# A change to a kernel

A Trainium2 kernel in Tile. Each change is traced through the code before it is run; then its result is given, and at the end why.

## The inputs

From the reference program:

~~~python
D_MODEL = 2048
BATCH = 1
SEQ = 256
DEPTH = 1
HEAD_DIM = 128
BRANCH_WIDTH = D_MODEL // 2
N_BRANCH = 3
PLE_DIM = 256
NORM_EPS = 1e-6
LRU_BLOCK = 64
LRU_BLOCKS = BRANCH_WIDTH // LRU_BLOCK
CONV_WIDTH = 4
LRU_C = 8.0
NSA_HEADS = BRANCH_WIDTH // HEAD_DIM
NSA_KV_HEADS = 2
NSA_GROUP = NSA_HEADS // NSA_KV_HEADS
NSA_KV_WIDTH = NSA_KV_HEADS * HEAD_DIM
CMP_BLOCK = 32
CMP_STRIDE = 16
CMP_HIDDEN = 256
SEL_BLOCK = 64
SEL_TOPK = 16
WINDOW = 512
NSA_Q_BLOCK = 32
FOX_HEADS = BRANCH_WIDTH // HEAD_DIM
FOX_Q_BLOCK = 128
FORGET_BIAS = 3.0
N_IN = sum(size for _, size in IN_SPLITS)
kernel_name = 'hybrid_rglru_nsa_fox_block'
~~~

The reference program's inputs, by name, type and shape:

~~~text
x: float32 [1, 256, 2048]
p: float32 [1, 1, 256, 256]
ln_gain: float32 [1, 2048]
w_in: float32 [1, 2048, 15904]
b_in: float32 [1, 15904]
conv_w: float32 [1, 4, 1024]
conv_b: float32 [1, 1024]
lru_wa: float32 [1, 16, 64, 64]
lru_ba: float32 [1, 1024]
lru_wx: float32 [1, 16, 64, 64]
lru_bx: float32 [1, 1024]
lru_lambda: float32 [1, 1024]
cmp_w1: float32 [1, 2, 4096, 256]
cmp_w2: float32 [1, 2, 256, 128]
cmp_pos: float32 [1, 2, 32, 128]
nsa_q_gain: float32 [1, 128]
nsa_k_gain: float32 [1, 128]
fox_q_gain: float32 [1, 128]
fox_k_gain: float32 [1, 128]
w_branch: float32 [1, 3, 1024, 2048]
w_out: float32 [1, 2048, 2048]
w_ple: float32 [1, 256, 2048]
ple_gain: float32 [1, 2048]
w_ple_gate: float32 [1, 2048, 2048]
~~~

## The kernel

This version passes the check below. Parts that the changes do not touch are left out, as marked.

~~~python
from collections import deque
from contextlib import ExitStack
import numpy as np
import concourse.bass as bass
import concourse.tile as tile
from concourse import mybir
from concourse._compat import with_exitstack
F32 = mybir.dt.float32
R32 = mybir.dt.float32r
AF = mybir.ActivationFunctionType
OP = mybir.AluOpType
AX = mybir.AxisListType
P = 128
D = 2048
S = 256
# ... lines 16 to 25 left out
KT = D // P
KW = 528
OFF = {}
# ... lines 29 to 37 left out
for _name, _n in (("ln_gain", 16), ("conv_w", 32), ("conv_b", 8), ("ba", 8), ("bx", 8), ("lam", 8),
                  ("nq", 1), ("nk", 1), ("fq", 1), ("fk", 1), ("pos", 64), ("lru_x", 8), ("cmp", 4),
                  ("lru_gate", 8), ("nsa_gate", 8), ("fox_gate", 8), ("merge", 48), ("ple", 16)):
# ... lines 41 to 50 left out
ROWS = [
    ("kk", 0, [("k_slc", 0, 256), ("k_win", 0, 256)]),
    ("vs", 0, [("v_slc", 0, 256), ("bgate", 0, 16)]),
    ("vs", 1, [("v_win", 0, 256), ("bgate", 16, 8), ("fox_f", 0, 8)]),
# ... lines 55 to 60 stand in the diff
    def item(kind, key, ks, n, src, rows=2, needs=(), starts=(), **more):
        return [dict(kind=kind, key=key, k=i, nk=rows, n=n, src=src, first=i == 0, last=i + rows == ks,
                     starts=starts if i == 0 else (),
                     needs=needs(i) if callable(needs) else needs if i == 0 else (), **more)
                for i in range(0, ks, rows)]
# ... lines 66 to 94 stand in the diff
        out += item("proj", c, 8, 512, ("w_branch", b, [(512 * j, 512)]),
                    needs=lambda k, b=b: (f"ysplit{b}{k // 2}",))
        if c == 3:
            out += cols("fox_gate", 0) + cols("fox_gate", 1)
    for j in range(4):
        out += item("out", j, KT, 512, ("w_out", None, [(512 * j, 512)]), needs=lambda k: (f"mt{k // 4}",))
    for c0, n in ((0, 512), (512, 512), (1024, 512), (1536, 256), (1792, 128), (1920, 128)):
        out += item("gate", (c0, n), KT, n, ("w_ple_gate", None, [(c0, n)]), rows=1024 // n,
                    needs=lambda k: (f"ht{k // 4}",))
    at = 0
# ... lines 105 to 108 left out
class Side:
    def __init__(self, banks, most):
        self.pending = deque()
        self.active = []
        self.urgent = []
# ... lines 114 to 119 stand in the diff
    def urge(self, name, gen):
# ... lines 121 to 128 stand in the diff
            for task in list(group):
                try:
                    moved |= bool(next(task[1]))
                except StopIteration:
                    self.done.add(task[0])
                    group.remove(task)
                    moved = True
        return moved or bool(self.pending and len(self.active) < self.most)
    def bank(self):
        while not self.free:
            yield False
        return self.free.pop(0)
    def pair(self):
        while True:
            for b in (0, 2):
                if b in self.free and b + 1 in self.free:
                    self.free.remove(b)
                    self.free.remove(b + 1)
# ... lines 147 to 153 stand in the diff
@with_exitstack
def block_kernel(ctx: ExitStack, tc: tile.TileContext, io):
    nc = tc.nc
    V, A, T, G = nc.vector, nc.scalar, nc.tensor, nc.gpsimd
    pool = lambda name, bufs=1, **k: ctx.enter_context(tc.tile_pool(name=name, bufs=bufs, **k))
# ... lines 159 to 168 stand in the diff
    uid = [0]
    def nm(s):
        uid[0] += 1
        return f"{s}_{uid[0]}"
    def big(shape, dt=F32, name="b8"):
        return k8.tile(shape, dt, tag="k8", name=nm("k8_" + name))
    def mid(shape, dt=F32, name="b4"):
        return k4.tile(shape, dt, tag="k4", name=nm("k4_" + name))
    def two(shape, dt=F32, name="b2"):
        return k2.tile(shape, dt, tag="k2", name=nm("k2_" + name))
    def one(shape, dt=F32, name="b1"):
        return k1.tile(shape, dt, tag="k1", name=nm("k1_" + name))
    def sml(shape, dt=F32, name="s"):
        return sp.tile(shape, dt, tag="sp", name=nm("sp_" + name))
# ... lines 183 to 185 left out
    pairs = [pp.tile([P, 2, 512], F32, name=f"pair{i}") for i in range(2)]
    def bk(b):
# ... lines 188 to 194 stand in the diff
            V.tensor_tensor(lo, src, f(hi), op=OP.subtract)
        else:
            A.activation(hi, src, AF.Copy, scale=scale)
            V.scalar_tensor_tensor(lo, src, scale, f(hi), op0=OP.mult, op1=OP.subtract)
    def mm3(out, lh, ll, rh, rl, start, stop):
        T.matmul(out, lh, rh, start=start, stop=False)
        T.matmul(out, lh, rl, start=False, stop=False)
        T.matmul(out, ll, rh, start=False, stop=stop)
    halves, total = plan()
    cuts = [h for h in halves if h["kind"] != "cmp"]
    for i, h in enumerate(halves):
        h["at"] = i
    for i, h in enumerate(cuts):
        h["nth"] = i
    wsrc = io["w"]
    assert total == wsrc.shape[0]
    def issue(h):
        m = h["nk"] * h["n"]
        raw = wp.tile([P, 1024], F32, tag="raw", bufs=RAW, name=nm("raw"))
        h["raw"] = raw
        nc.sync.dma_start(raw[:, :m], bass.AP(tensor=wsrc.tensor, offset=wsrc.offset + h["off"],
                                              ap=[[m, P], [1, m]]))
    def cut(h):
        m = h["nk"] * h["n"]
        wh = wp.tile([P, 1024], R32, tag="wh", bufs=3, name=nm("wh"))
        wl = wp.tile([P, 1024], R32, tag="wl", bufs=3, name=nm("wl"))
        split(wh[:, :m], wl[:, :m], h["raw"][:, :m])
        h["wh"] = wh[:, :m].rearrange("p (k n) -> p k n", n=h["n"])
        h["wl"] = wl[:, :m].rearrange("p (k n) -> p k n", n=h["n"])
    turn = [0]
    def by_rows(h, x):
# ... lines 226 to 229 left out
        for k in range(h["nk"]):
            hi, lo = x(h["k"] + k)
# ... lines 232 to 236 left out
    def by_cols(h, x):
        if h["first"]:
            turn[0] ^= 1
        nct = h["n"] // P
        out = [mains[2 * turn[0] + c // 2][:, (c % 2) * S:(c % 2 + 1) * S] for c in range(nct)]
        for k in range(h["nk"]):
            hi, lo = x(h["k"] + k)
            a, z = h["first"] and k == 0, h["last"] and k == h["nk"] - 1
            for c in range(nct):
                cs = slice(c * P, (c + 1) * P)
                mm3(out[c], h["wh"][:, k, cs], h["wl"][:, k, cs], hi, lo, a and c % 2 == 0, z and c % 2 == min(1, nct - 1))
        return out
    def banks_of(h):
        nct = h["n"] // P
        return [(mains[2 * turn[0] + q][:, :min(2, nct - 2 * q) * S], 2 * q, min(2, nct - 2 * q))
                for q in range((nct + 1) // 2)]
# ... lines 253 to 274 stand in the diff
    tri = mask2[:, 1, :]
    cmask = cst[:, CST["cmask"]:CST["cmask"] + 32].rearrange("p (t c) -> p t c", t=2)
    def vcol(name, i=0):
        return vec[:, VEC[name] + i:VEC[name] + i + 1]
    e_dram = dp.tile([P, KT, S], F32, name="e_dram")
    c_dram = dp.tile([8, S], F32, name="c_dram")
    half_n = cp.tile([P, 8], F32, name="half_n")
    ones = cp.tile([P, P], F32, name="ones")
    V.memset(half_n, -0.5)
    V.memset(ones, 1.0)
    def rsqrt(out, ss, n):
        V.tensor_scalar(out, ss, 1.0 / n, EPS, op0=OP.mult, op1=OP.add)
        rows, m = out.shape[0], out.shape[1]
        G.tensor_tensor(out, out, half_n[:rows, :m], op=OP.pow)
    def softplus(out, x, n):
        a, b, c, d = (sml([P, n], name="spl") for _ in range(4))
        V.scalar_tensor_tensor(a, x, -1.0, x, op0=OP.mult, op1=OP.max)
        A.activation(a, a, AF.Exp, scale=-1.0)
        V.tensor_scalar(b, a, 2.0, None, op0=OP.add)
        V.reciprocal(b, b)
        V.tensor_tensor(a, a, b, op=OP.mult)
        V.tensor_tensor(b, a, a, op=OP.mult)
        V.tensor_scalar(c, b, 1.0 / 17, None, op0=OP.mult)
        for m in (15, 13, 11, 9, 7, 5, 3):
            V.scalar_tensor_tensor(c, c, 1.0 / m, b, op0=OP.add, op1=OP.mult)
# ... lines 300 to 318 stand in the diff
        rsqrt(r, bk(b)[:, :4], D)
# ... lines 320 to 326 stand in the diff
        V.tensor_copy(out, bk(b)[:, S:])
        side.back(b)
        st[name] = out
    hn = [(big([P, 8, S], R32, name="hnh"), big([P, 8, S], R32, name="hnl")) for _ in range(2)]
# ... lines 331 to 333 left out
    gqf = cp.tile([P, 1], F32, name="gqf")
    bg = cp.tile([P, NT, 24], F32, name="bg")
# ... lines 336 to 354 stand in the diff
        nl = sml([P, 8], name="nl")
        V.tensor_scalar(nl, vec[:, VEC["lam"]:VEC["lam"] + 8], -1.0, None, op0=OP.mult)
        softplus(spc, nl, 8)
        V.tensor_scalar(spn, spc, -8.0, None, op0=OP.mult)
        V.tensor_scalar(spc, spc, 8.0, None, op0=OP.mult)
        V.tensor_scalar(gqn, vcol("nq"), SCALE, None, op0=OP.mult)
        V.tensor_scalar(gqf, vcol("fq"), SCALE, None, op0=OP.mult)
        yield True
    def ple_chunk(h):
        j = h["key"]
        if j == 0:
            st["e"] = [big([P, 8, S], name="e") for _ in range(2)]
        for ap, c, m in banks_of(h):
            k = 4 * (j % 2) + c
# ... lines 369 to 375 stand in the diff
            if k % 2:
                yield True
        for i in range(2):
            G.dma_start(e_dram[:, 8 * i:8 * i + 8, :], e[i])
        yield True
    def silu_cols(dst, k0, out, name):
# ... lines 382 to 393 stand in the diff
        wd = mid([P, 2, 2, P], name="wd")
        G.dma_start(wd, io["wd"][:, 2 * i:2 * i + 2])
        for c in range(2):
            ct = 2 * i + c
            V.tensor_scalar(uc[:, c, :], u[:, ct, :], vcol("conv_w", 4 * ct + 3), vcol("conv_b", ct),
                            op0=OP.mult, op1=OP.add)
            for s in (1, 2, 3):
                V.scalar_tensor_tensor(uc[:, c, s:], u[:, ct, :S - s], vcol("conv_w", 4 * ct + 3 - s),
                                       uc[:, c, s:], op0=OP.mult, op1=OP.add)
            yield True
        split(uch, ucl, uc)
        yield True
# ... lines 406 to 413 stand in the diff
                    uch[:, c, :], ucl[:, c, :], True, True)
        yield True
        rec, inp, th = (two([P, 2, S], name="lru") for _ in range(3))
        for c in range(2):
            ct = 2 * i + c
            A.activation(rec[:, c, :], bk(b + c)[:, :S], AF.Sigmoid, bias=vcol("ba", ct))
            A.activation(inp[:, c, :], bk(b + c)[:, S:], AF.Sigmoid, bias=vcol("bx", ct))
        side.back(b, b + 1)
        yield True
        for c in range(2):
            ct = 2 * i + c
            A.activation(th[:, c, :], rec[:, c, :], AF.Tanh, scale=spc[:, ct:ct + 1])
        for c in range(2):
            ct = 2 * i + c
            A.activation(rec[:, c, :], rec[:, c, :], AF.Exp, scale=spn[:, ct:ct + 1])
        V.tensor_tensor(inp, inp, uc, op=OP.mult)
        yield True
        A.activation(uc, rec, AF.Square)
        V.scalar_tensor_tensor(th, uc, 1.0, th, op0=OP.add, op1=OP.mult)
        yield True
        A.activation(th, th, AF.Sqrt)
        V.tensor_tensor(th, th, inp, op=OP.mult)
        yield True
        for c in range(2):
# ... lines 438 to 444 stand in the diff
            src = z[:, 2 * kv:2 * kv + 2, :]
            win = bass.AP(tensor=src.tensor, offset=src.offset,
                          ap=[list(src.ap[0]), [1, NR], [S, 2], [16, NCMP]])
            pos = vec[:, VEC["pos"] + NR * kv:VEC["pos"] + NR * (kv + 1)]
            V.tensor_tensor(x.rearrange("p r (g i) -> p r g i", g=2), win,
                            pos[:, :, None, None].to_broadcast([P, NR, 2, NCMP]), op=OP.add)
            st["xs"].append(x)
            yield True
    def cmp_end():
        b = st["cmpb"]
        hp = bk(b)[:, :4 * 32].rearrange("p (q i) -> p q i", q=4)[:, :, :30]
        hid, sg = (one([P, 4, 30], name="hid") for _ in range(2))
# ... lines 457 to 463 stand in the diff
            for q in range(2):
                T.matmul(bk(b)[:NCMP, 256 + g * P:256 + (g + 1) * P], hid[:, 2 + q, g * NCMP:(g + 1) * NCMP],
                         w2[:, 1, q, :], start=q == 0, stop=q == 1)
        yield True
        split(vch, vcl, bk(b)[:NCMP, 256:512].rearrange("p (g d) -> p g d", g=2))
        ss, kc = sml([P, 1], name="kcs"), one([P, P], name="kc")
        A.activation(kc[:30, :], bk(b)[:30, 128:256], AF.Square, accum_out=ss[:30, :])
# ... lines 471 to 477 stand in the diff
        yield from side.wait("kk")
        split(st["kh"][:, :, 256:271], st["kl"][:, :, 256:271], src, vcol("nk"))
        side.back(b)
        yield True
    def norm_rows(z, n, dst):
        m = n // P
        ss = sml([P, NT, m], name="nss")
        for t in range(NT):
            junk = two([P, m, P], name="junk")
            A.activation(junk.rearrange("p h d -> p (h d)"), z[t], AF.Square)
            V.tensor_reduce(ss[:, t, :], junk, axis=AX.X, op=OP.add)
# ... lines 489 to 492 left out
        for t in range(NT):
            V.tensor_tensor(dst(t), z[t].rearrange("p (h d) -> p h d", h=m),
                            ss[:, t, :, None].to_broadcast([P, m, P]), op=OP.mult)
        yield True
    def kk_task(z):
        zn = [two([P, 4, P], name="zn") for _ in range(NT)]
# ... lines 499 to 504 stand in the diff
            yield True
            for g in range(2):
                src = bk(b)[:, g * S:(g + 1) * S].rearrange("p (t k) -> p t k", t=2)
                def to(x):
                    return bass.AP(tensor=x.tensor, offset=x.offset + g * KW + sw * P,
                                   ap=[list(x.ap[0]), [272, 2], [1, P]])
                split(to(st["kh"]), to(st["kl"]), src, vcol("nk"))
            side.back(b)
            yield True
    def nsa_task(g, pr, t):
        yield from side.wait(f"q{g}", "kks", "cmpend", "vec")
# ... lines 516 to 521 stand in the diff
        yield True
# ... lines 523 to 529 stand in the diff
                mm3(bk(b + 1)[:, :256], qh[:, a, :], ql[:, a, :], kh[:, g, 272:KW], kl[:, g, 272:KW], True, True)
        def views(p):
            return [bass.AP(tensor=p.tensor, offset=p.offset + w * P, ap=[list(p.ap[0]), [272, t + 1], [1, P]])
                    for w in range(2)]
        def soft(b, p, m, s):
            V.tensor_tensor_reduce(p[:, 256:272], bk(b)[:, 256:272], cmask[:, t, :], -1.0, FLOOR,
                                   OP.add, OP.min, m[:, 0:1])
            for w, pv in enumerate(views(p)):
# ... lines 538 to 543 left out
            A.activation(p[:, 256:272], p[:, 256:272], AF.Exp, bias=m[:, 0:1], scale=-1.0, accum_out=s[:, 0:1])
            for w, pv in enumerate(views(p)):
                A.activation(pv, pv, AF.Exp, bias=m[:, 1 + w:2 + w], scale=-1.0, accum_out=s[:, 1 + w:2 + w])
        def weigh(p, s, h):
# ... lines 548 to 551 left out
            for w, pv in enumerate(views(p)):
                V.tensor_scalar(pv, pv, s[:, 1 + w:2 + w], None, op0=OP.mult)
        ps = []
        for a in range(2):
            b = yield from (side.pair() if t else side.bank())
            scores(b, a)
            yield True
            p = k2.tile([P, KW], F32, tag="prob", bufs=PROB, name=nm("prob"))
            m, s = sml([P, 3], name="m"), sml([P, 3], name="sm")
            soft(b, p, m, s)
            side.back(*([b, b + 1] if t else [b]))
# ... lines 563 to 569 stand in the diff
            for i, c in enumerate((0, 128, 272, 400)[:nb]):
                T.transpose(bk(b)[:, i * P:(i + 1) * P], ps[a][:, c:c + P], ident)
# ... lines 572 to 584 stand in the diff
            rh = pth[:, i].rearrange("p a q -> p (a q)")
            rl = ptl[:, i].rearrange("p a q -> p (a q)")
            mm3(out, vh[:, sw, blk, g, :], vl[:, sw, blk, g, :], rh, rl, i == 0, False)
# ... lines 588 to 594 stand in the diff
        yield True
    def forget_task():
        yield from side.wait("vec")
# ... lines 598 to 604 stand in the diff
        yield True
# ... lines 606 to 612 stand in the diff
        V.tensor_scalar(cq.rearrange("p t h -> p (t h)"), bk(b)[:, :16], -1.0, None, op0=OP.mult)
        side.back(b)
        yield True
    def fox_task(h):
# ... lines 617 to 622 stand in the diff
        for i, x in enumerate((fq, fk)):
            for t in range(NT):
                T.transpose(bk(b)[:, i * S + t * P:i * S + (t + 1) * P], x[:, h, t, :], ident)
        yield True
        qh, ql, kh, kl = (one([P, S], R32, name="fx") for _ in range(4))
# ... lines 628 to 634 stand in the diff
        bias = two([P, 3 * P], name="fbias")
        V.scalar_tensor_tensor(bias[:, :P], nck[:, :P], cq[:, 0, h:h + 1], tri, op0=OP.add, op1=OP.add)
        V.scalar_tensor_tensor(bias[:, P:], nck, cq[:, 1, h:h + 1],
                               mask2.rearrange("p b k -> p (b k)"), op0=OP.add, op1=OP.add)
        yield True
        p = two([P, 3 * P], name="fprob")
        m, s = sml([P, 2], name="fm"), sml([P, 2], name="fs")
        cols = (slice(0, P), slice(P, 3 * P))
        for t in range(NT):
            V.tensor_tensor_reduce(p[:, cols[t]], bk(b)[:, cols[t]], bias[:, cols[t]], -1.0, FLOOR,
                                   OP.add, OP.min, m[:, t:t + 1])
            A.activation(p[:, cols[t]], p[:, cols[t]], AF.Exp, bias=m[:, t:t + 1], scale=-1.0, accum_out=s[:, t:t + 1])
# ... lines 647 to 650 left out
        for t in range(NT):
# ... lines 652 to 658 stand in the diff
        yield True
# ... lines 660 to 666 stand in the diff
        yield True
        A.activation(fq[:, h].rearrange("p t d -> p (t d)"), bk(b)[:, :S], AF.Copy)
        side.back(b)
# ... lines 670 to 675 stand in the diff
            if gate is not None:
                V.tensor_tensor(s, s, gate[:, i:i + 2, :], op=OP.mult)
            split(yh[:, i:i + 2, :], yl[:, i:i + 2, :], s)
            side.done.add(f"{name}{i // 2}")
            yield True
    def start(name):
        if name == "ysplit0":
            st["ys"] = (big([P, 8, S], R32, name="yh"), big([P, 8, S], R32, name="yl"))
            side.urge(name, y_split(name, st["yl"], [f"lru{q}" for q in range(4)]))
            for hh in range(8):
                side.add(f"fox{hh}", fox_task(hh))
        elif name == "ysplit1":
# ... lines 688 to 694 stand in the diff
            split(hi[:, k:k + 2, :], lo[:, k:k + 2, :], src[j // 2][:, k:k + 2, :], scale)
            yield True
    def rows_chunk(h, out):
        what, c, n, bias = h["what"], h["key"], h["n"], st["bias"]
        if what == "fox_v":
            if c == 0:
                st["fv"] = big([P, 8, NT, P], name="fv")
            for t in range(NT):
                V.tensor_tensor(st["fv"][:, 4 * c:4 * c + 4, t, :], out[t].rearrange("p (h d) -> p h d", h=4),
                                bias.rearrange("p (h d) -> p h d", h=4), op=OP.add)
            side.done.add(f"fv{c}")
            return
        z = [two([P, 512], name="z") for _ in range(NT)]
        for t in range(NT):
            V.tensor_tensor(z[t][:, :n], out[t], bias[:, :n], op=OP.add)
        if what == "kk":
# ... lines 711 to 716 left out
        elif what == "vs":
# ... lines 718 to 720 left out
            for t in range(NT):
                split(st["vh"][:, c, t], st["vl"][:, c, t], z[t][:, :256].rearrange("p (g d) -> p g d", g=2))
                b = bg[:, t, 16 * c:16 + 8 * c]
                A.activation(b, z[t][:, 256:272 - 8 * c], AF.Tanh, scale=0.5)
# ... lines 725 to 729 left out
        elif what == "nsa_q":
            if c == 0:
                st["qn"] = big([P, 8, NT, P], name="qn")
# ... lines 733 to 736 left out
        else:
            key = "fq" if what == "fox_q" else "fk"
# ... lines 739 to 773 stand in the diff
    def proj_chunk(h):
        b, j = divmod(h["key"], 4)
        if b == 0 and j == 0:
            st["merged"] = [big([P, 8, S], name="merged") for _ in range(2)]
        for ap, c, _ in banks_of(h):
# ... lines 779 to 786 left out
        if b == 2:
            if j == 0:
                st["mt"] = [(big([P, 8, S], R32, name="mth"), big([P, 8, S], R32, name="mtl")) for _ in range(2)]
            side.urge(f"mt{j}", split_cols(f"mt{j}", st["mt"], st["merged"], j, 0.5))
    def out_chunk(h):
        j = h["key"]
        if j == 0:
            st["h"] = [big([P, 8, S], name="h") for _ in range(2)]
            st["ht"] = [(big([P, 8, S], R32, name="hth"), big([P, 8, S], R32, name="htl")) for _ in range(2)]
        for ap, c, m in banks_of(h):
# ... lines 797 to 799 left out
        side.urge(f"ht{j}", split_cols(f"ht{j}", st["ht"], st["h"], j))
    def gate_chunk(h):
        c0, n = h["key"]
        for ap, c, m in banks_of(h):
            k = c0 // P + c
            s = two([P, 2 * S], name="fin")[:, :m * S]
            A.activation(s, ap, AF.Tanh, scale=0.5)
            V.scalar_tensor_tensor(s, s, 1.0, st["ec"][:, c:c + m, :].rearrange("p a s -> p (a s)"),
                                   op0=OP.add, op1=OP.mult)
            V.tensor_tensor(s, s, st["h"][k // 8][:, k % 8:k % 8 + m, :].rearrange("p a s -> p (a s)"), op=OP.add)
# ... lines 810 to 816 stand in the diff
        elif h["kind"] == "out":
            st["xc"] = mid([P, 4, S], name="xc")
            G.dma_start(st["xc"], io["xT"][:, 4 * h["key"]:4 * h["key"] + 4])
        elif h["kind"] == "gate":
# ... lines 821 to 828 stand in the diff
                assert n < 2000, name
# ... lines 830 to 853 stand in the diff
        if kind == "ple":
            by_cols(h, lambda k: (pTh[:, k, :], pTl[:, k, :]))
        elif kind == "cols":
            out = by_cols(h, halves_of(hn))
        elif kind == "rows":
            out = by_rows(h, halves_of(hn))
        elif kind == "proj":
            by_cols(h, lambda k: (st["ys"][0][:, k, :], st["ys"][1][:, k, :]))
        elif kind == "out":
            by_cols(h, halves_of(st["mt"]))
        elif kind == "gate":
            by_cols(h, halves_of(st["ht"]))
        else:
            kv = h["key"]
            if h["first"] and kv == 0:
                while not side.free:
                    side.tick()
                st["cmpb"] = side.free.pop()
            raw = h["raw"].rearrange("p (k n) -> p k n", n=HID)
            for k in range(h["nk"]):
                for q in range(2):
                    T.matmul(bk(st["cmpb"])[:, (2 * kv + q) * 32:(2 * kv + q) * 32 + 30],
                             raw[:, k, q * P:(q + 1) * P], st["xs"][kv][:, h["k"] + k, :],
                             start=h["first"] and k == 0 and kv == 0 and q == 0,
                             stop=h["last"] and k == h["nk"] - 1 and kv == 1 and q == 1)
            if h["last"] and kv == 1:
                side.add("cmpend", cmp_end())
# ... lines 881 to 886 stand in the diff
                rows_chunk(h, out)
            elif kind == "proj":
                proj_chunk(h)
            elif kind == "out":
# ... lines 891 to 896 stand in the diff
    while side.tick():
# ... lines 898 to 904 stand in the diff
        name, i, seg = h["src"]
        w = arrays[name] if i is None else arrays[name][i]
        rows = slice(h["k"] * P, (h["k"] + h["nk"]) * P)
        w = np.concatenate([w[rows, a:a + m] for a, m in seg], axis=1)
        parts.append(w.reshape(h["nk"], P, h["n"]).transpose(1, 0, 2).ravel())
    return np.concatenate(parts)
# ... lines 911 to 920 left out
def kernel(x, p, ln_gain, w_in, b_in, conv_w, conv_b, lru_wa, lru_ba, lru_wx, lru_bx, lru_lambda,
# ... lines 922 to 927 left out
    bias = lambda nm, n: col(a(b_in)[OFF[nm]:OFF[nm] + n])
# ... lines 929 to 933 left out
    vec = np.concatenate([
# ... lines 935 to 941 left out
    ], axis=1)
# ... lines 943 to 956 left out
    io = {k[3:]: nc.dram_tensor(k, v.shape, F32, kind="ExternalInput").ap() for k, v in arrays.items()}
    io["out"] = nc.dram_tensor("out_0", (P, KT, S), F32, kind="ExternalOutput").ap()
# ... lines 959 to 962 left out
~~~

## The check

Each version is built for the chip and then run in the instruction-level simulator with its race detector on. The run must end, and the outputs must be finite and agree with the reference within bounds. A version can fail by a data race, a semaphore race, a deadlock, NaN or inf, wrong values, a read of memory that it has not written, or a refusal by the build. The simulator fills memory that was never written with NaN and refuses most reads of bytes that still belong to an earlier tile. Tile gives a tile its slot at its first write; tiles of one tag take their slots in the order in which the code first writes them, while other ready work may be reordered; a deadlock over slots is found when the kernel is built.

## Change 1, to the kernel above

~~~diff
--- before.py
+++ after.py
@@ -55,6 +55,10 @@
     ("nsa_q", 0, [("nsa_q", 0, 512)]),
     ("nsa_q", 1, [("nsa_q", 512, 512)]),
 ] + [(nm, c, [(nm, 512 * c, 512)]) for c in range(2) for nm in ("fox_q", "fox_k", "fox_v")]
+LAG = 2
+def lag():
+    for _ in range(LAG):
+        yield True
 def segments(cols):
     return [(OFF[nm] + a, n) for nm, a, n in cols]
 def plan():
@@ -66,29 +70,25 @@
     def cols(what, c, starts=(), parts=None):
         parts = parts or [(what, 512 * c, 512)]
         return item("cols", c, KT, 512, ("w_in", None, segments(parts)), what=what, starts=starts)
-    out = []
+    def rows(first, last):
+        for r in range(first, last):
+            what, c, parts = ROWS[r]
+            yield item("rows", c, KT, sum(m for _, _, m in parts), ("w_in", None, segments(parts)), what=what,
+                       boff=sum(m for _, _, ps in ROWS[:r] for _, _, m in ps))
+    out = cols("cmp", 0, parts=[("k_cmp", 0, 256), ("v_cmp", 0, 256)]) + cols("lru_x", 0) + cols("lru_x", 1)
+    base = cols("lru_gate", 0) + cols("lru_gate", 1)
+    for r in rows(0, 3):
+        base += r
     for j in range(4):
-        out += item("ple", j, 2, 512, ("w_ple", None, [(512 * j, 512)]))
-    out += cols("cmp", 0, parts=[("k_cmp", 0, 256), ("v_cmp", 0, 256)])
-    lru = [h for what in ("lru_x", "lru_gate") for c in range(2) for h in cols(what, c)]
+        base += item("ple", j, 2, 512, ("w_ple", None, [(512 * j, 512)]))
     cmp = [h for kv in range(2) for h in item("cmp", kv, NR, HID, ("cmp_w1", kv, [(0, HID)]), rows=4,
                                               needs=("cmpx",))]
-    out += lru[:4]
-    lru = lru[4:]
-    while lru:
-        out += lru[:2] if len(lru) <= 2 * len(cmp) else lru[:1]
-        lru = lru[2:] if len(lru) <= 2 * len(cmp) else lru[1:]
-        out += cmp[:1]
-        cmp = cmp[1:]
-    out += cmp
-    boff = 0
-    for what, c, parts in ROWS:
-        seg = segments(parts)
-        n = sum(m for _, m in seg)
-        out += item("rows", c, KT, n, ("w_in", None, seg), what=what, boff=boff)
-        boff += n
-        if what == "nsa_q":
-            out += cols("nsa_gate", c)
+    for i in range(0, len(base), 2):
+        out += base[i:i + 2] + cmp[i // 2:i // 2 + 1]
+    for c, r in enumerate(rows(3, 5)):
+        out += r + cols("nsa_gate", c)
+    for r in rows(5, len(ROWS)):
+        out += r
     for c in range(12):
         b, j = divmod(c, 4)
         out += cols("merge", c, starts=(f"ysplit{b}",) if j == 0 else ())
@@ -114,6 +114,7 @@
         self.most = most
         self.free = list(banks)
         self.used = []
+        self.now = 0
         self.done = set()
     def add(self, name, gen):
         self.pending.append((name, gen))
@@ -121,8 +122,9 @@
         self.urgent.append((name, gen))
     def tick(self):
         moved = bool(self.used)
-        self.free = sorted(self.free + self.used)
-        self.used = []
+        self.now += 1
+        self.free = sorted(self.free + [b for t, b in self.used if t <= self.now])
+        self.used = [(t, b) for t, b in self.used if t > self.now]
         while len(self.active) < self.most and self.pending:
             self.active.append(self.pending.popleft())
         for group in (self.urgent, self.active):
@@ -147,7 +149,7 @@
                     return b
             yield False
     def back(self, *banks):
-        self.used += banks
+        self.used += [(self.now + LAG, b) for b in banks]
     def wait(self, *names):
         while not all(n in self.done for n in names):
             yield False
@@ -159,10 +161,10 @@
     cp = pool("cp")
     wp = pool("wp")
     k8 = pool("k8", 11)
-    k4 = pool("k4", 4)
+    k4 = pool("k4", 5)
     k2 = pool("k2", 9)
-    k1 = pool("k1", 10)
-    sp = pool("sp", 12)
+    k1 = pool("k1", 15)
+    sp = pool("sp", 6)
     pp = pool("pp", 1, space=bass.MemoryType.PSUM)
     dp = pool("dp", 1, space=bass.MemoryType.DRAM)
     ctx.enter_context(tc.manual_schedule())
@@ -188,7 +190,7 @@
         return pairs[b // 2][:, b % 2, :]
     def bk2(b):
         return pairs[b // 2]
-    side = Side(range(4), 2)
+    side = Side(range(4), 3)
     def split(hi, lo, src, scale=None):
         if scale is None:
             A.activation(hi, src, AF.Copy)
@@ -253,22 +255,17 @@
     def halves_of(pairs_):
         return lambda k: (pairs_[k // 8][0][:, k % 8, :], pairs_[k // 8][1][:, k % 8, :])
     st = {}
-    pT = two([P, 2, S], name="pT")
     xT = [big([P, 8, S], name="xT") for _ in range(2)]
     cst = cp.tile([P, N_CST], F32, name="cst")
     vec = cp.tile([P, N_VEC], F32, name="vec")
     w2 = cp.tile([P, 2, 2, P], F32, name="w2")
-    nc.sync.dma_start(pT, io["pT"])
+    def x_pair(i):
+        return xT[i // 4][:, 2 * (i % 4):2 * (i % 4) + 2, :]
     A.dma_start(vec, io["vec"])
+    for i in range(LOADS):
+        nc.sync.dma_start(x_pair(i), io["xT"][:, 2 * i:2 * i + 2])
+        issue(halves[i])
     A.dma_start(cst, io["cst"])
-    issue(halves[0])
-    nc.sync.dma_start(xT[0][:, :4, :], io["xT"][:, :4])
-    nc.sync.dma_start(xT[0][:, 4:, :], io["xT"][:, 4:8])
-    issue(halves[1])
-    nc.sync.dma_start(xT[1][:, :4, :], io["xT"][:, 8:12])
-    nc.sync.dma_start(xT[1][:, 4:, :], io["xT"][:, 12:])
-    for i in range(2, LOADS):
-        issue(halves[i])
     G.dma_start(w2, io["w2"])
     ident = cst[:, CST["ident"]:CST["ident"] + 128]
     mask2 = cst[:, CST["mask"]:CST["mask"] + 256].rearrange("p (b k) -> p b k", b=2)
@@ -300,19 +297,19 @@
         V.scalar_tensor_tensor(c, c, 1.0, a, op0=OP.add, op1=OP.mult)
         V.tensor_scalar(d, x, 0.0, None, op0=OP.max)
         V.scalar_tensor_tensor(out, c, 2.0, d, op0=OP.mult, op1=OP.add)
-    def row_scales(name, tiles):
-        parts = []
-        for x in tiles:
-            sq = big([P, 8, S], name="sq")
-            q = one([P, S], name="sqs")
+    def squares(x, acc, first):
+        if first:
+            A.activation(acc, x, AF.Square)
+        else:
+            sq = two([P, 2, S], name="sq")
             A.activation(sq, x, AF.Square)
-            V.tensor_reduce(q, sq.rearrange("p k s -> p s k"), axis=AX.X, op=OP.add)
-            parts.append(q)
-            yield True
+            V.tensor_tensor(acc, acc, sq, op=OP.add)
+    def row_scales(name, acc):
         b = yield from side.bank()
+        yield from lag()
         for t in range(NT):
-            for i, q in enumerate(parts):
-                T.matmul(bk(b)[:, 2 * t:2 * t + 2], q[:, t * P:(t + 1) * P], ones[:, :2],
+            for i in range(2):
+                T.matmul(bk(b)[:, 2 * t:2 * t + 2], acc[:, i, t * P:(t + 1) * P], ones[:, :2],
                          start=i == 0, stop=i == 1)
         yield True
         r = sml([P, 4], name="rsc")
@@ -320,7 +317,7 @@
         dg = one([P, S], name="dg")
         for t in range(NT):
             V.tensor_scalar(dg[:, t * P:(t + 1) * P], ident, r[:, 2 * t:2 * t + 1], None, op0=OP.mult)
-        yield True
+        yield from lag()
         T.matmul(bk(b)[:, S:], ones, dg, start=True, stop=True)
         yield True
         out = one([P, S], name="rs")
@@ -336,19 +333,17 @@
     ff = cp.tile([P, NT, 8], F32, name="ff")
     cq = cp.tile([P, NT, 8], F32, name="cq")
     vch, vcl = (cp.tile([NCMP, 2, P], R32, name=n) for n in ("vch", "vcl"))
-    pTh, pTl = two([P, 2, S], R32, name="pTh"), two([P, 2, S], R32, name="pTl")
-    def hn_task():
-        yield from row_scales("rs", xT)
-        for k in range(KT):
-            x = xT[k // 8][:, k % 8, :]
-            A.activation(x, x, AF.Copy, scale=vcol("ln_gain", k))
-        yield True
-        for k in range(0, KT, 2):
-            ks = slice(k % 8, k % 8 + 2)
-            x = xT[k // 8][:, ks, :]
-            V.tensor_tensor(x, x, st["rs"][:, None, :].to_broadcast([P, 2, S]), op=OP.mult)
-            split(hn[k // 8][0][:, ks, :], hn[k // 8][1][:, ks, :], x)
-            yield True
+    xacc = two([P, 2, S], name="xacc")
+    def hn_first(i):
+        hi, lo = (t[:, 2 * (i % 4):2 * (i % 4) + 2, :] for t in hn[i // 4])
+        for k in range(2):
+            split(hi[:, k, :], lo[:, k, :], x_pair(i)[:, k, :], vcol("ln_gain", 2 * i + k))
+    def hn_again(i):
+        hi, lo = (t[:, 2 * (i % 4):2 * (i % 4) + 2, :] for t in hn[i // 4])
+        x = x_pair(i)
+        for k in range(2):
+            V.scalar_tensor_tensor(x[:, k, :], x[:, k, :], vcol("ln_gain", 2 * i + k), st["rs"], op0=OP.mult, op1=OP.mult)
+        split(hi, lo, x)
     def vec_task():
         a = VEC["lru_gate"]
         V.tensor_scalar(vec[:, a:], vec[:, a:], 0.5, None, op0=OP.mult)
@@ -369,7 +364,11 @@
             A.activation(st["e"][j // 2][:, k:k + m, :].rearrange("p a s -> p (a s)"), ap, AF.Copy)
     def ple_task():
         e = st["e"]
-        yield from row_scales("ers", e)
+        acc = two([P, 2, S], name="eacc")
+        for k in range(0, KT, 2):
+            squares(e[k // 8][:, k % 8:k % 8 + 2, :], acc, k == 0)
+            yield True
+        yield from row_scales("ers", acc)
         for k in range(KT):
             x = e[k // 8][:, k % 8, :]
             V.scalar_tensor_tensor(x, x, vcol("ple", k), st["ers"], op0=OP.mult, op1=OP.mult)
@@ -382,12 +381,15 @@
         for c, ps in enumerate(out):
             hb = vcol(name, k0 + c)
             t = one([P, S], name="th")
+            x = dst[:, k0 + c, :]
             A.activation(t, ps, AF.Tanh, bias=hb, scale=0.5)
-            x = dst[:, k0 + c, :]
-            V.tensor_scalar(x, ps, 0.5, hb, op0=OP.mult, op1=OP.add)
+            A.activation(x, ps, AF.Identity, bias=hb, scale=0.5)
             V.scalar_tensor_tensor(x, t, 1.0, x, op0=OP.add, op1=OP.mult)
+            if c % 2:
+                yield True
     def lru_task(i):
-        yield from side.wait("vec")
+        yield from side.wait("vec", "lru_x0", "lru_x1", f"gl{i // 2}")
+        yield True
         u, g = st["u"], st["gl"]
         uc, ucl = two([P, 2, S], name="uc"), two([P, 2, S], R32, name="ucl")
         uch = two([P, 2, S], R32, name="uch")
@@ -406,8 +408,8 @@
         wds = mid([P, 2, 2, 2, P], R32, name="wds")
         wdh, wdl = wds[:, 0], wds[:, 1]
         split(wdh, wdl, wd)
-        yield True
         b = yield from side.pair()
+        yield from lag()
         for c in range(2):
             for q in range(2):
                 mm3(bk(b + c)[:, q * S:(q + 1) * S], wdh[:, c, q, :], wdl[:, c, q, :],
@@ -438,7 +440,18 @@
             V.tensor_tensor_scan(inp[:, c, :], rec[:, c, :], th[:, c, :], 0.0, op0=OP.mult, op1=OP.add)
         V.tensor_tensor(st["yl"][:, 2 * i:2 * i + 2, :], inp, g[:, 2 * i:2 * i + 2, :], op=OP.mult)
         yield True
-    def cmp_task(z):
+    def unscaled(banks, dst, name, k0):
+        yield from side.wait("rs", "vec")
+        for ap, c, m in banks:
+            x = dst[:, c:c + m, :]
+            V.tensor_tensor(x, ap.rearrange("p (a s) -> p a s", s=S),
+                            st["rs"][:, None, :].to_broadcast([P, m, S]), op=OP.mult)
+            for i in range(c, c + m):
+                A.activation(dst[:, i, :], dst[:, i, :], AF.Identity, bias=vcol(name, k0 + i))
+            yield True
+    def cmp_task(banks):
+        z = mid([P, 4, S], name="zc")
+        yield from unscaled(banks, z, "cmp", 0)
         st["xs"] = []
         for kv in range(2):
             x = mid([P, NR, 2 * NCMP], name="xs")
@@ -457,7 +470,7 @@
         A.activation(sg, hp, AF.Tanh, scale=0.5)
         V.tensor_scalar(sg, sg, 1.0, 0.5, op0=OP.add, op1=OP.mult)
         V.tensor_tensor(hid, hp, sg, op=OP.mult)
-        yield True
+        yield from lag()
         for q in range(2):
             T.matmul(bk(b)[:30, 128:256], hid[:, q, :], w2[:, 0, q, :], start=q == 0, stop=q == 1)
         for g in range(2):
@@ -471,7 +484,7 @@
         rsqrt(ss[:30, :], ss[:30, :], HD)
         yield True
         V.tensor_scalar(kc[:30, :], bk(b)[:30, 128:256], ss[:30, :], None, op0=OP.mult)
-        yield True
+        yield from lag()
         T.transpose(bk(b)[:, :30], kc[:30, :], ident[:30, :30])
         yield True
         src = bk(b)[:, :30].rearrange("p (g i) -> p g i", g=2)
@@ -499,6 +512,7 @@
         yield from norm_rows(z, 512, lambda t: zn[t])
         for sw in range(2):
             b = yield from side.bank()
+            yield True
             for g in range(2):
                 for t in range(NT):
                     T.transpose(bk(b)[:, g * S + t * P:g * S + (t + 1) * P], zn[t][:, 2 * sw + g, :], ident)
@@ -516,6 +530,7 @@
         heads = [4 * g + 2 * pr, 4 * g + 2 * pr + 1]
         qn, kh, kl, vh, vl = st["qn"], st["kh"], st["kl"], st["vh"], st["vl"]
         nb = 2 * (t + 1)
+        yield True
         b = yield from side.bank()
         for a in range(2):
             T.transpose(bk(b)[:, a * P:(a + 1) * P], qn[:, heads[a], t, :], ident)
@@ -523,7 +538,7 @@
         qh, ql = one([P, 2, P], R32, name="qh"), one([P, 2, P], R32, name="ql")
         split(qh, ql, bk(b)[:, :S].rearrange("p (a q) -> p a q", a=2), gqn)
         side.back(b)
-        yield True
+        yield from lag()
         def scores(b, a):
             mm3(bk(b)[:, :272], qh[:, a, :], ql[:, a, :], kh[:, g, :272], kl[:, g, :272], True, True)
             if t:
@@ -563,7 +578,7 @@
             yield True
             weigh(p, s, heads[a])
             ps.append(p)
-        yield True
+        yield from lag()
         pth, ptl = mid([P, 4, 2, P], R32, name="pth"), mid([P, 4, 2, P], R32, name="ptl")
         for a in range(2):
             b = yield from side.bank()
@@ -572,13 +587,14 @@
             yield True
             split(pth[:, :nb, a, :], ptl[:, :nb, a, :], bk(b)[:, :nb * P].rearrange("p (i q) -> p i q", i=nb))
             side.back(b)
+        yield True
         b = yield from side.bank()
         for a in range(2):
             T.transpose(bk(b)[:16, 256 + a * P:256 + (a + 1) * P], ps[a][:, 256:272], ident)
         yield True
         pch, pcl = one([16, 2, P], R32, name="pch"), one([16, 2, P], R32, name="pcl")
         split(pch, pcl, bk(b)[:16, 256:512].rearrange("p (a q) -> p a q", a=2))
-        yield True
+        yield from lag()
         out = bk(b)[:, :S]
         for i in range(nb):
             blk, sw = divmod(i, 2)
@@ -588,7 +604,7 @@
         mm3(out, vch[:, g, :], vcl[:, g, :], pch[:NCMP].rearrange("p a q -> p (a q)"),
             pcl[:NCMP].rearrange("p a q -> p (a q)"), False, True)
         yield True
-        yield from side.wait(f"gaten{g}")
+        yield from side.wait(f"gn{g}")
         V.tensor_tensor(qn[:, heads[0]:heads[0] + 2, t, :], out.rearrange("p (a q) -> p a q", a=2),
                         st["gn"][:, heads[0]:heads[0] + 2, t * P:(t + 1) * P], op=OP.mult)
         side.back(b)
@@ -598,7 +614,7 @@
         x, lf = sml([P, 2 * 8], name="nf"), sml([P, 2 * 8], name="lf")
         V.tensor_scalar(x, ff.rearrange("p t h -> p (t h)"), -1.0, None, op0=OP.mult)
         softplus(lf, x, 16)
-        yield True
+        yield from lag()
         b = yield from side.bank()
         for t in range(NT):
             T.transpose(bk(b)[:8, t * P:(t + 1) * P], lf[:, 8 * t:8 * t + 8], ident)
@@ -606,7 +622,7 @@
         c = one([8, S], name="csum")
         V.tensor_tensor_scan(c, ones[:8, 0:1].to_broadcast([8, S]), bk(b)[:8, :S], 0.0, op0=OP.mult, op1=OP.add)
         G.dma_start(c_dram, c)
-        yield True
+        yield from lag()
         for t in range(NT):
             T.transpose(bk(b)[:, t * 8:(t + 1) * 8], c[:, t * P:(t + 1) * P], ident[:8, :8])
         yield True
@@ -617,6 +633,7 @@
         c = h // 4
         yield from side.wait(f"fq{c}", f"fk{c}", f"fv{c}", "forget", "vec")
         fq, fk, fv = st["fq"], st["fk"], st["fv"]
+        yield True
         nck = one([P, S], name="nck")
         G.dma_start(nck, bass.AP(tensor=c_dram.tensor, offset=c_dram.offset + h * S, ap=[[0, P], [1, S]]))
         b = yield from side.bank()
@@ -628,7 +645,7 @@
         split(qh, ql, bk(b)[:, :S], gqf)
         split(kh, kl, bk(b)[:, S:], vcol("fk"))
         side.back(b)
-        yield True
+        yield from lag()
         b = yield from side.bank()
         mm3(bk(b)[:, :P], qh[:, :P], ql[:, :P], kh[:, :P], kl[:, :P], True, True)
         mm3(bk(b)[:, P:P + S], qh[:, P:], ql[:, P:], kh, kl, True, True)
@@ -652,7 +669,7 @@
             V.tensor_scalar(p[:, cols[t]], p[:, cols[t]], s[:, t:t + 1], None, op0=OP.mult)
         vh, vl = (one([P, S], R32, name="fx") for _ in range(2))
         split(vh, vl, fv[:, h].rearrange("p t d -> p (t d)"))
-        yield True
+        yield from lag()
         b = yield from side.bank()
         for i in range(3):
             T.transpose(bk(b)[:, i * P:(i + 1) * P], p[:, i * P:(i + 1) * P], ident)
@@ -660,7 +677,7 @@
         pth, ptl = two([P, 3 * P], R32, name="fpth"), two([P, 3 * P], R32, name="fptl")
         split(pth, ptl, bk(b)[:, :3 * P])
         side.back(b)
-        yield True
+        yield from lag()
         b = yield from side.bank()
         mm3(bk(b)[:, :S], vh[:, :P], vl[:, :P], pth[:, :S], ptl[:, :S], True, False)
         mm3(bk(b)[:, P:S], vh[:, P:], vl[:, P:], pth[:, S:], ptl[:, S:], False, True)
@@ -670,6 +687,7 @@
         yield True
     def y_split(name, src, names, gate=None):
         yield from side.wait(*names)
+        yield True
         yh, yl = st["ys"]
         for i in range(0, 8, 2):
             s = src[:, i:i + 2, :]
@@ -688,7 +706,7 @@
             side.urge(name, y_split(name, st["qn"].rearrange("p h t q -> p h (t q)"), NSA))
         else:
             side.urge(name, y_split(name, st["fq"].rearrange("p h t q -> p h (t q)"),
-                                    [f"fox{q}" for q in range(8)], st["gf"]))
+                                    [f"fox{q}" for q in range(8)] + ["gf0", "gf1"], st["gf"]))
     def split_cols(name, dst, src, j, scale=None):
         hi, lo = dst[j // 2]
         for k in (4 * (j % 2), 4 * (j % 2) + 2):
@@ -739,35 +757,29 @@
             if c == 0:
                 st[key] = big([P, 8, NT, P], name=key)
             side.add(f"{key}{c}", norm_rows(z, 512, lambda t: st[key][:, 4 * c:4 * c + 4, t, :]))
+    def read_by(name, gen):
+        side.urge(name, gen)
+        reader[turn[0]] = name
     def cols_chunk(h, out):
         what, c = h["what"], h["key"]
         if what == "cmp":
-            z = mid([P, 4, S], name="zc")
-            for i, ps in enumerate(out):
-                A.activation(z[:, i, :], ps, AF.Identity, bias=vcol("cmp", i))
-            side.add("cmpx", cmp_task(z))
+            read_by("cmpx", cmp_task(banks_of(h)))
         elif what == "lru_x":
             if c == 0:
                 st["u"] = big([P, 8, S], name="u")
-            for i, ps in enumerate(out):
-                A.activation(st["u"][:, 4 * c + i, :], ps, AF.Identity, bias=vcol("lru_x", 4 * c + i))
-        elif what == "lru_gate":
-            if c == 0:
-                st["gl"] = big([P, 8, S], name="gl")
-                st["yl"] = big([P, 8, S], name="yl")
-            silu_cols(st["gl"], 4 * c, out, what)
-            side.add(f"lru{2 * c}", lru_task(2 * c))
-            side.add(f"lru{2 * c + 1}", lru_task(2 * c + 1))
-        elif what == "nsa_gate":
-            if c == 0:
-                st["gn"] = big([P, 8, S], name="gn")
-            silu_cols(st["gn"], 4 * c, out, what)
-            side.done.add(f"gaten{c}")
-        elif what == "fox_gate":
-            if c == 0:
-                st["gf"] = big([P, 8, S], name="gf")
-            silu_cols(st["gf"], 4 * c, out, what)
+            read_by(f"lru_x{c}", unscaled(banks_of(h), st["u"][:, 4 * c:4 * c + 4, :], "lru_x", 4 * c))
         else:
+            key = {"lru_gate": "gl", "nsa_gate": "gn", "fox_gate": "gf"}.get(what)
+            if key:
+                if c == 0:
+                    st[key] = big([P, 8, S], name=key)
+                read_by(f"{key}{c}", silu_cols(st[key], 4 * c, out, what))
+                if what == "lru_gate":
+                    if c == 0:
+                        st["yl"] = big([P, 8, S], name="yl")
+                    side.add(f"lru{2 * c}", lru_task(2 * c))
+                    side.add(f"lru{2 * c + 1}", lru_task(2 * c + 1))
+                return
             st["mg"] = mg = [two([P, 2, S], name="mg") for _ in range(2)]
             for i, ps in enumerate(out):
                 A.activation(mg[i // 2][:, i % 2, :], ps, AF.Tanh, bias=vcol("merge", 4 * c + i), scale=0.5)
@@ -810,7 +822,7 @@
             nc.sync.dma_start(io["out"][:, k:k + m, :], s.rearrange("p (a s) -> p a s", s=S))
     def before(h):
         if h["kind"] == "rows":
-            st["bias"] = b = wp.tile([P, 512], F32, tag="bias", bufs=2, name=nm("bias"))
+            st["bias"] = b = wp.tile([P, 512], F32, tag="bias", bufs=1, name=nm("bias"))
             src = io["b_in"]
             G.dma_start(b[:, :h["n"]], bass.AP(tensor=src.tensor, offset=src.offset + h["boff"],
                                                ap=[[0, P], [1, h["n"]]]))
@@ -821,8 +833,14 @@
             c0, n = h["key"]
             st["ec"] = mid([P, n // P, S], name="ec")
             G.dma_start(st["ec"], e_dram[:, c0 // P:(c0 + n) // P, :])
+    reader = [None, None]
     def need(h):
-        for name in h["needs"]:
+        wait = list(h["needs"])
+        if h["first"] and h["kind"] != "cmp":
+            if reader[turn[0] ^ 1]:
+                wait.append(reader[turn[0] ^ 1])
+            reader[turn[0] ^ 1] = None
+        for name in wait:
             n = 0
             while name not in side.done:
                 n += 1
@@ -830,24 +848,27 @@
                 side.tick()
             if n:
                 STALLS.append((h["kind"], h["key"], h["k"], name, n))
-    split(pTh, pTl, pT)
-    cut(cuts[0])
-    cut(cuts[1])
+    side.add("vec", vec_task())
+    for i in range(2):
+        hn_first(i)
+        cut(cuts[i])
     ready, nth = 2, 0
-    side.add("hn", hn_task())
-    side.add("vec", vec_task())
     for i, h in enumerate(halves):
         if i + LOADS < len(halves):
+            if i + LOADS < 8:
+                nc.sync.dma_start(x_pair(i + LOADS), io["xT"][:, 2 * (i + LOADS):2 * (i + LOADS) + 2])
             issue(halves[i + LOADS])
         nth = h.get("nth", nth)
+        if i + 2 < 8:
+            hn_first(i + 2)
         while ready < len(cuts) and ready <= nth + 2 and cuts[ready]["at"] < i + LOADS:
             cut(cuts[ready])
             ready += 1
+        if i < 8:
+            squares(x_pair(i), xacc, i == 0)
+        if i == 8:
+            side.urge("rs", row_scales("rs", xacc))
         kind = h["kind"]
-        if kind == "cols" and "hn" not in side.done:
-            while "hn" not in side.done:
-                side.tick()
-            side.add("ple", ple_task())
         need(h)
         if h["first"]:
             before(h)
@@ -881,6 +902,8 @@
         if h["last"]:
             if kind == "ple":
                 ple_chunk(h)
+                if h["key"] == 3:
+                    side.add("ple", ple_task())
             elif kind == "cols":
                 cols_chunk(h, out)
             elif kind == "rows":
@@ -891,6 +914,14 @@
                 out_chunk(h)
             elif kind == "gate":
                 gate_chunk(h)
+        if h["kind"] != "ple" and halves[min(i + 6, len(halves) - 1)]["kind"] == "ple" and "pT" not in st:
+            st["pT"] = pT = two([P, 2, S], name="pT")
+            G.dma_start(pT, io["pT"])
+        if halves[min(i + 3, len(halves) - 1)]["kind"] == "ple" and "pTs" not in st:
+            st["pTs"] = pTh, pTl = two([P, 2, S], R32, name="pTh"), two([P, 2, S], R32, name="pTl")
+            split(pTh, pTl, st["pT"])
+        if 16 <= i < 24:
+            hn_again(i - 16)
         for name in h["starts"]:
             start(name)
         side.tick()
@@ -898,7 +929,7 @@
         pass
     assert not side.active and not side.urgent
 STALLS = []
-RAW, LOADS, PROB = 6, 5, 4
+RAW, LOADS, PROB = 5, 4, 4
 def stream(arrays):
     parts = []
     for h in plan()[0]:
~~~

### Trace

1. The diff, in order.
- `LAG`/`lag()` added.
- `plan()`: order becomes cmp, lru_x0, lru_x1, then a base list (lru_gate, kk, vs0, vs1, ple) with one cmp_w1 half per two base halves, then nsa rows and gates, then fox rows.
- `Side`: returned banks come back `LAG` ticks later. `most` 2 to 3.
- Pools: k4 4 to 5, k1 10 to 15, sp 12 to 6, bias 2 to 1, raw 6 to 5, `LOADS` 5 to 4.
- x loads by pair, interleaved with weights.
- `squares`, `row_scales` on a running sum. `hn_first`, `hn_again`, `unscaled`.
- silu and lru/cmp evacuation become generators, guarded by `reader`.
- Tasks gain yields. pT is loaded late.

2. Is the late norm correct? `hn_first` splits x times gain, with no row scale. Halves 0..7 are cmp, 8..15 lru_x0, 16..23 lru_x1, each group 16 k-tiles in pairs. `unscaled` multiplies those outputs by `st["rs"]`, then adds the bias with Identity. `hn_again(i - 16)` runs after the matmuls of half i. At i=16 it rewrites pair 0, just read by lru_x1's first half; at i=20 pair 4; at i=23 pair 7. Half 24 (lru_gate) reads fully scaled operands. The arithmetic is gain times rs once on each path.

3. Is `st["rs"]` written before `hn_again(0)`? It is urged at i=8. At i=16 `need` checks `reader[turn ^ 1]`, the banks cmp used, so it ticks until `cmpx` is done, and that task waits for `"rs", "vec"`. Closed. `squares(x_pair(i))` for i=0..7 reads raw x; `hn_first` writes only hn, and `hn_again` first changes x at i=16.

4. x loads: pairs 0..3 before the loop, pairs 4..7 at i=0..3. `hn_first(2)` runs at i=0 and `hn_first(6)` at i=4, after pair 6's load at i=2. `hn_first(7)` is at i=5. Every byte is written first.

5. Weight rings: at half i, `issue(halves[i+4])` needs a fifth raw slot beside those of i to i+3, and the cut or cmp matmuls of i-1 are already written. Cuts require `at < i + LOADS`. With a cmp half between, cut nth+2 sits at most at i+3, so it is issued. Live wh tiles are nth..nth+2, three slots.

6. Can a main bank be overwritten before a deferred reader finishes? `banks_of(h)` is evaluated at the call, so it captures the current turn. `need` for the next group on that turn waits for the stored name before `by_cols` toggles. The reader entry is cleared only after the name joins the wait list. gl, gn, gf, lru_x and cmpx all go through `read_by`. The toggle lines in `by_rows` are left out; nothing in the diff alters them. Tile also orders bank accesses.

7. Names: `gaten{g}` becomes `gn{g}`, added by the urgent finish. `y_split` for fox waits for gf0 and gf1. `lru_task` waits for both lru_x and its gl. `ple_task` starts after key 3, when all e is written. pT is written up to six halves ahead and pTh/pTl three ahead, under `st` guards. ple's lambda reads the rebound locals pTh and pTl, assigned before the first ple half.

8. Legality: Identity reads PSUM on ScalarE and writes SBUF; `scalar_tensor_tensor` in `hn_again` has x and rs in SBUF with a [P,1] scalar. The Trainium skill (GPSIMD page) bars PSUM from GpSimd; `rsqrt` still puts its PSUM read on VectorE before the GpSimd pow. No illegal operand shows.

9. k2 (9 slots) with three lru tasks: a task holds uc, uch, ucl before its matmul, then uc, rec, inp, th. cmp keeps one bank, so only one pair exists and tasks pass it serially. Let lru0 start at tick s: sigmoids s+7, banks free s+9, lru1 sigmoids s+12. lru2 and lru3 need gl1, about 12 halves after gl0, so they write uch/ucl near s+15. By then lru1 has dropped uc (last read s+14) and holds 3. Sum 3+3+3 = 9. It fits with no slack.

10. k4 (5) there: xs0 ends with kv 0's eight cmp halves, about base half 16. Then xs1, wd2, wd3 and one waiting wds make 4, plus one new wds is 5. Closed on this timing.

11. k4 with nsa: three tasks could want pth and ptl, 6 tiles against 5. Is the stagger enough? ple_task holds a lane about 24 ticks after ple's last half. nsa_q0 ends at tick 8; nsa0 starts near 11, nsa1 12, nsa2 26, nsa3 29, q1's norm 30, nsa4 33. pth is written at step 12 and last read near step 17: 37..42, 40..45, 44... At most two sets overlap. Pair waits shift this; the printed schedule gives no triple.

12. Fox tasks, three in step: nck, qh, ql, kh, kl give 15 k1 tiles for 15 slots; m and s give 6 sp for 6. silu's `th` for fox_gate comes 48 halves later, after the foxes. Banks returned at steps 3, 6, 10 are free at 5, 8, 12, in time for the next `side.bank()` at 5, 9, 12.

13. sp in `forget_task`: x, a, b, c, d, lf are six names, but a and b are read last before lf is written, so live tiles stay under 6 beside one `ss`.

14. k8 (11): at merged[1], hn 4, qn, fq, fv, ys 2, merged 2 is 11 if fk is free. The last fox wave transposes fk near tick 28 against proj 2 at about 35. Closed by seven ticks. The homes of kh/kl/vh/vl are left out, so the sum during nsa is not formed, nor is the SBUF total. The pool changes add 9216 and remove 6144 bytes, less a little for sp.

15. bias with one slot: the next chunk's DMA follows the previous chunk's V reads in code, so Tile orders it.

16. Weighing: values, bank guards and rings close. Slot pressure is the risk, being exact in k1, sp and k2. The riskiest new access is the delayed read of the main banks, closed by `wait.append(reader[turn[0] ^ 1])`. The forecast is a pass, with a slot deadlock at build as the main alternative.

Verdict before the run: it passes the check (chance of passing: 66 in 100).

### Result

The version passed the check.

## Why change 1 passed

A near version deadlocked:

~~~text
DeadlockException: Deadlock detected!
Tile k4_wds_166_1476 (needed by I-1477, InstActivation from kernel.py::196) is waiting for a slot of tag 'k4' of pool 'k4' (bufs=4); all of that tag's slots are held by k4_wd_154_1379, k4_wd_158_1388, k4_xs_91_804, k4_xs_95_840.
Tile raw_179_1586 (needed by I-1587, InstDMACopy from kernel.py::217) is waiting for a slot of tag 'raw' of pool 'wp' (bufs=6); all of that tag's slots are held by raw_160_1412, raw_163_1446, raw_168_1482, raw_169_1492, raw_172_1534, raw_178_1571.
If the tiles on a line above must be live at the same time, raise bufs= for their tag or give some of them another tag.
  line 980, in kernel: with tile.TileContext(nc) as tc:
~~~

From that version to this one (the hunks that bear on the fault; 7 others are left out):

~~~diff
--- before.py
+++ after.py
@@ -162,8 +162,8 @@
     wp = pool("wp")
     k8 = pool("k8", 11)
-    k4 = pool("k4", 4)
+    k4 = pool("k4", 5)
     k2 = pool("k2", 9)
-    k1 = pool("k1", 10)
-    sp = pool("sp", 12)
+    k1 = pool("k1", 15)
+    sp = pool("sp", 6)
     pp = pool("pp", 1, space=bass.MemoryType.PSUM)
     dp = pool("dp", 1, space=bass.MemoryType.DRAM)
@@ -191,5 +191,5 @@
     def bk2(b):
         return pairs[b // 2]
-    side = Side(range(4), 2)
+    side = Side(range(4), 3)
     def split(hi, lo, src, scale=None):
         if scale is None:
@@ -761,12 +758,15 @@
                 st[key] = big([P, 8, NT, P], name=key)
             side.add(f"{key}{c}", norm_rows(z, 512, lambda t: st[key][:, 4 * c:4 * c + 4, t, :]))
+    def read_by(name, gen):
+        side.urge(name, gen)
+        reader[turn[0]] = name
     def cols_chunk(h, out):
         what, c = h["what"], h["key"]
         if what == "cmp":
-            side.urge("cmpx", cmp_task(banks_of(h)))
+            read_by("cmpx", cmp_task(banks_of(h)))
         elif what == "lru_x":
             if c == 0:
                 st["u"] = big([P, 8, S], name="u")
-            side.urge(f"lru_x{c}", unscaled(banks_of(h), st["u"][:, 4 * c:4 * c + 4, :], "lru_x", 4 * c))
+            read_by(f"lru_x{c}", unscaled(banks_of(h), st["u"][:, 4 * c:4 * c + 4, :], "lru_x", 4 * c))
         else:
             key = {"lru_gate": "gl", "nsa_gate": "gn", "fox_gate": "gf"}.get(what)
@@ -834,6 +834,12 @@
             st["ec"] = mid([P, n // P, S], name="ec")
             G.dma_start(st["ec"], e_dram[:, c0 // P:(c0 + n) // P, :])
+    reader = [None, None]
     def need(h):
-        for name in h["needs"]:
+        wait = list(h["needs"])
+        if h["first"] and h["kind"] != "cmp":
+            if reader[turn[0] ^ 1]:
+                wait.append(reader[turn[0] ^ 1])
+            reader[turn[0] ^ 1] = None
+        for name in wait:
             n = 0
             while name not in side.done:
@@ -920,5 +930,5 @@
     assert not side.active and not side.urgent
 STALLS = []
-RAW, LOADS, PROB = 6, 5, 4
+RAW, LOADS, PROB = 5, 4, 4
 def stream(arrays):
     parts = []
~~~

The place that could most easily break is tag `k4` while the first two `lru_task`s run. `cmp_task` writes both `xs` tiles, and each is read until its last `T.matmul` in the cmp halves. When `gl0` is done, only about four cmp halves have been issued, so both `xs` are still live. `lru0` and `lru1` each write a `wd`, which makes four, and `split(wdh, wdl, wd)` then needs a `wds` before its `wd` can be released.

The near version had `k4 = pool("k4", 4)`. Its message shows that set: two `wd` and two `xs` hold the slots, and `k4_wds_166_1476` waits at I-1477, a ScalarE activation. Likely the cuts behind it on ScalarE could not free their `raw` tiles, so the loads stopped too, and the cmp matmuls that would free `xs` never ran.

`k4 = pool("k4", 5)` gives the first `wds` a slot; its split frees one `wd`, whose slot serves the second `wds`. The third lane of `Side(range(4), 3)` adds no third `wd` there, because `lru2` waits for `gl1`, eight base halves later, when the eight cmp halves of kv 0 have been issued. The rule, a tile keeps its slot until its last access, here its last reader, comes from the message and the code. The deferred PSUM readers are held by `wait.append(reader[turn[0] ^ 1])`.

On a chip. No chip run of this version is shown, and a pass in the simulator leaves that open.

The trace in hindsight. The forecast was right. The pass rests on the `k4` bound, and step 10 only half reached it: it counted `lru2` and `lru3`, after `xs0` had gone. The tighter moment is earlier: two `xs`, two `wd` and one `wds`, five tiles in five slots, which is the near message plus one. Step 9's sum of nine leaves out the `z` tiles of kk; the result settles that doubt, and shows that no slot deadlock arose where steps 11, 12 and 14 feared it, but it does not confirm their tick counts. Steps 9 to 12 and 14 rested on estimated ticks, step 6 on left-out toggle lines, and step 14 did not form the SBUF total. Step 16 named the main-bank reads as riskiest; step 6's guard for them is real, but the near run says nothing about it.

To carry over. When a change interleaves two streams whose tiles share one tag, count that tag at the first overlap, including the output tile that must get a slot before its input's slot can be freed.
